# A change to a kernel

A Trainium2 kernel in raw Bass. Each change is traced through the code before it is run; then its result is given, and at the end why.

## The inputs

From the reference program:

~~~python
D_MODEL = 1024
BATCH = 1
SEQ = 256
DEPTH = 1
DEC_BATCH = 8
DEC_SEQ = 4
PAST_LEN = 2048
PAGE_SIZE = 128
A_HEADS = 8
A_HEAD_DIM = 64
A_WIDTH = A_HEADS * A_HEAD_DIM
DILATED = ((128, 1), (512, 4), (2048, 16))
WIN_MAX = max(w for w, _ in DILATED)
QB = 128
POOL_WINDOWS = (2, 4, 8, 16)
POOL_GROUPS = len(POOL_WINDOWS)
B_WIDTH = D_MODEL - A_WIDTH
POOL_GROUP_DIM = B_WIDTH // POOL_GROUPS
POOL_STATE = max(POOL_WINDOWS) - 1
MIX_IN = 3 * A_WIDTH + B_WIDTH
MIX_OUT = A_WIDTH + B_WIDTH
N_MEM = 256
X_HEADS = 4
X_HEAD_DIM = D_MODEL // X_HEADS
X_WIDTH = X_HEADS * X_HEAD_DIM
N_EXPERTS = 32
TOP_K = 4
D_FF = D_MODEL
SWIGLU_LIMIT = 7.0
SWIGLU_ALPHA = 1.702
MOE_BLOCK = 128
N_BUCKETS = 32
REL_MAX_DIST = WIN_MAX
RMS_EPS = 1e-6
NEG = -1e30
kernel_name = 'hybrid_dilated_pool_moe_decode_step'
_drawn_inputs = setup_inputs
def setup_inputs(seed: int = 0) -> dict:
    key = jax.random.key(seed)
    ks = iter(jax.random.split(key, 32))
    def nrm(shape, scale=1.0):
        return jax.random.normal(next(ks), shape, jnp.float32) * scale
    def gain(shape):
        return 1.0 + nrm(shape, 0.05)
    lb = min(WIN_MAX, PAST_LEN)
    return {
        'x_prompt': nrm((BATCH, SEQ, D_MODEL)),
        'x_sample': nrm((DEC_BATCH, DEC_SEQ, D_MODEL)),
        'cache_k_win': nrm((DEPTH, DEC_BATCH, lb, A_HEADS, A_HEAD_DIM)),
        'cache_v_win': nrm((DEPTH, DEC_BATCH, lb, A_HEADS, A_HEAD_DIM)),
        'state_pool': nrm((DEPTH, DEC_BATCH, POOL_STATE, B_WIDTH)),
        'cache_mem_k': nrm((DEPTH, DEC_BATCH, N_MEM, X_HEADS, X_HEAD_DIM)),
        'cache_mem_v': nrm((DEPTH, DEC_BATCH, N_MEM, X_HEADS, X_HEAD_DIM)),
        'mem_prompt': nrm((BATCH, N_MEM, D_MODEL)),
        'rel_bias': nrm((N_BUCKETS, A_HEADS), 0.5),
        'g_mix': gain((DEPTH, D_MODEL)),
        'w_in': nrm((DEPTH, D_MODEL, MIX_IN), D_MODEL ** -0.5),
        'w_pool': nrm((DEPTH, POOL_GROUPS, POOL_GROUP_DIM, POOL_GROUP_DIM), POOL_GROUP_DIM ** -0.5),
        'pool_scale': gain((DEPTH, B_WIDTH)),
        'w_out': nrm((DEPTH, MIX_OUT, D_MODEL), MIX_OUT ** -0.5),
        'g_mem': gain((DEPTH, D_MODEL)),
        'g_x': gain((DEPTH, D_MODEL)),
        'w_xq': nrm((DEPTH, D_MODEL, X_WIDTH), D_MODEL ** -0.5),
        'w_xk': nrm((DEPTH, D_MODEL, X_WIDTH), D_MODEL ** -0.5),
        'w_xv': nrm((DEPTH, D_MODEL, X_WIDTH), D_MODEL ** -0.5),
        'w_xo': nrm((DEPTH, X_WIDTH, D_MODEL), X_WIDTH ** -0.5),
        'g_ff': gain((DEPTH, D_MODEL)),
        'w_router': nrm((DEPTH, D_MODEL, N_EXPERTS), D_MODEL ** -0.5),
        'b_router': nrm((DEPTH, N_EXPERTS), 0.01),
        'w_gate_up': nrm((DEPTH, N_EXPERTS, D_MODEL, 2 * D_FF), D_MODEL ** -0.5),
        'b_gate_up': nrm((DEPTH, N_EXPERTS, 2 * D_FF), 0.01),
        'w_down': nrm((DEPTH, N_EXPERTS, D_FF, D_MODEL), D_FF ** -0.5),
        'b_down': nrm((DEPTH, N_EXPERTS, D_MODEL), 0.01),
        'g_final': gain((D_MODEL,)),
    }
def setup_inputs(seed=0):
    import zlib
    import numpy as np
    out = dict(_drawn_inputs(seed))
    spreads = {}
    factors = {'g_x': 3.142, 'b_gate_up': 8.0, 'b_down': 8.0}
    for name, (base, spread) in spreads.items():
        noise = np.random.default_rng([zlib.crc32(name.encode()), seed]).standard_normal(out[name].shape)
        drawn = base * np.exp(spread * noise) if base else spread * noise
        out[name] = __import__('jax').numpy.asarray(drawn.astype(out[name].dtype))
    for name, factor in factors.items():
        out[name] = (out[name] * factor).astype(out[name].dtype)
    return out
~~~

## The kernel

This version passes the check below. Parts that the changes do not touch are left out, as marked.

~~~python
import math
from contextlib import ExitStack
import concourse.bass as bass
import numpy as np
from concourse import mybir
P = 128
D = 1024
KC = D // P
SEQ, DEC_B, DEC_T = 256, 8, 4
NS = DEC_B * DEC_T
T = SEQ + NS
TOK = [(0, P), (P, P), (SEQ, NS)]
PAST = 2048
HEADS, HD = 8, 64
AW = HEADS * HD
# ... lines 16 to 41 left out
def constants():
# ... lines 43 to 51 left out
    window += [bias_rows(128 + t - r, np.where(r >= t, 0.0, NEG)) for t in range(DEC_T)]
    key_t = np.arange(NS) % DEC_T
    fresh = [bias_rows(t - key_t, 0.0) for t in range(DEC_T)]
    kb, kt = np.arange(NS)[:, None] // DEC_T, np.arange(NS)[:, None] % DEC_T
    qb, qt = np.arange(NS)[None, :] // DEC_T, np.arange(NS)[None, :] % DEC_T
    fresh_mask = np.where((kb == qb) & (kt <= qt), np.where(kt == qt, math.log(3.0), 0.0), NEG)
    first = np.array([[1.0 / min(i + 1, w) for i in range(16)] for w in POOLW])
    n = np.arange(NTAB)
    col = np.arange(AW)
    own = ((p[:, None] // 32 == p[:, None] // 8 % 4) & (p[:, None] % 8 == col[None, :] // HD)).astype(np.float32)
    diag = np.concatenate([own, (p[:, None] // 32 == np.arange(DEC_T)[None, :]).astype(np.float32)], 1)
# ... lines 63 to 79 left out
def build(nc, i, o):
    f32, bf16, u32, i32 = mybir.dt.float32, mybir.dt.bfloat16, mybir.dt.uint32, mybir.dt.int32
    ALU, ACT, AX = mybir.AluOpType, mybir.ActivationFunctionType, mybir.AxisListType
    ds = bass.ds
    ctx = ExitStack()
    with ctx:
        def sb(name, shape, dt=f32):
            return ctx.enter_context(nc.sbuf_tensor(name, shape, dt))
        def sem(name):
            return ctx.enter_context(nc.semaphore(name))
        toep_dram = nc.dram_tensor("toep_dram", (HEADS, TOEP), f32, kind="Internal").ap()
# ... lines 91 to 98 left out
        att = sb("att", [P, 10112])
# ... lines 100 to 112 left out
        kwin = [wf[:, 4608 * s:4608 * s + 4608].rearrange("p (s n) -> p s n", n=AW) for s in range(2)]
        kfirst = slimf[:, 3584:8192].rearrange("p (s n) -> p s n", n=AW)
        vwin = wf[:, 9216:13824].rearrange("p (s n) -> p s n", n=AW)
        prod = wf[:, 13824:15360].rearrange("p (s n) -> p s n", n=AW)
        prod_first = slimf[:, 512:2048].rearrange("p (s n) -> p s n", n=AW)
        pool_rows = slimf[0:NS, 2048:3072]
        cmem = [wf[:, 2048 * s:2048 * s + 2048].rearrange("p (m n) -> p m n", n=D) for s in range(8)]
        qn = att[:, 0:1536].rearrange("p (t n) -> p t n", n=AW)
        kn = att[:, 1536:3072].rearrange("p (t n) -> p t n", n=AW)
        vn = att[:, 3072:4608].rearrange("p (t n) -> p t n", n=AW)
        qkvn = att[:, 0:4608].rearrange("p (c t n) -> p c t n", c=3, n=AW)
        qT = att[:, 4608:5760].rearrange("p (c n) -> p c n", n=T)
        kT = att[:, 5760:6912].rearrange("p (c n) -> p c n", n=T)
        UP = STATE + SEQ
        uP = att[:, 6912:6912 + 4 * UP].rearrange("p (g n) -> p g n", n=UP)
        bias = att[:, 8000:10048].rearrange("p (h n) -> p h n", n=SEQ)
        mvf = mv[:, :, :].rearrange("p t n -> p (t n)")
        dT = mvf[:, 0:1152].rearrange("p (g n) -> p g n", n=T)
        US = STATE + DEC_T
# ... lines 132 to 137 left out
        before = mkTf[:, 256:384]
# ... lines 139 to 144 left out
        toep_sb = att[0:HEADS, 8000:8000 + TOEP]
        anti = hn[:, 2, 788:788 + P]
        S_ = [small[:, 128 * s:128 * s + 96].rearrange("p (k t h) -> p k t h", k=3, t=DEC_T) for s in range(2)]
        bs = att[:, 10048:10048 + 64]
        bsw = sb("bsw", [P, 3, DEC_T, HEADS])
        bfr = sb("bfr", [NS, DEC_B, DEC_T, HEADS])
        pp = sb("pp", [P, 4, DEC_T, HEADS])
        pr = sb("pr", [P, 4, DEC_T, HEADS])
        fmask = sb("fmask", [NS, NS])
        cfirst = bs.rearrange("p (g n) -> p g n", n=16)
        pscale = sb("pscale", [P, 4])
        mx = small[:, 256:288]
        gm = small[:, 288:320]
        zs = small[:, 320:352]
        zz = small[:, 352:384]
# ... lines 160 to 165 stand in the diff
        ktm = [att[:, 2048 * s:2048 * s + 2048].rearrange("p (k n) -> p k n", n=NMEM) for s in range(2)]
        QB = DEC_B * (NS + DEC_T)
        qm = att[:, 4608:4608 + KC * QB]
        xown = hn[:, 0:2, :].rearrange("p t n -> p (t n)")[:, 0:D + 16]
        px = att[:, 4096:4352]
        pxT = att[:, 4608:5120].rearrange("p (m b n) -> p m b n", m=2, n=32)
        xkept = [wf[:, 12288 + 1024 * s:13312 + 1024 * s] for s in range(2)]
        logit = att[:, 4096:4192].rearrange("p (t n) -> p t n", n=EXPERTS)
        top = att[:, 4192:4216].rearrange("p (t n) -> p t n", n=8)
        idxf = att[:, 4216:4240].rearrange("p (t n) -> p t n", n=8)
        gate = sb("gate", [P, 3, TOPK])
        hot = att[:, 4240:4624].rearrange("p (t k n) -> p t k n", k=TOPK, n=EXPERTS)
        msk = att[:, 4624:4720].rearrange("p (t n) -> p t n", n=EXPERTS)
        gmat = att[:, 4720:4816].rearrange("p (t n) -> p t n", n=EXPERTS)
        posn = att[:, 4816:4912].rearrange("p (t n) -> p t n", n=EXPERTS)
        prodr = att[:, 4912:5296].rearrange("p (t k n) -> p t k n", k=TOPK, n=EXPERTS)
        gT = att[0:EXPERTS, 5336:5336 + T]
        brow = att[0:1, 5632:5664]
        cntf = att[0:1, 5664:5665]
        table = att[:, 5760:5760 + 3 * NTAB].rearrange("p (t n) -> p t n", n=NTAB)
        expert1 = att[0:96, 6260:6260 + NTAB]
        parts = att[0:96, 6912:7936].bitcast(bf16)
        braw = att[0:96, 8000:10048]
        bdn = scr[0:EXPERTS, 0:D]
        onehot = att[:, 0:192].bitcast(bf16).rearrange("p (t n) -> p t n", n=2 * CAP)
        xe = [att[:, 8000 + 1024 * s:9024 + 1024 * s].rearrange("p (k n) -> p k n", n=2 * CAP) for s in range(2)]
        gc, uc, gu, sg = (att[:, 512 * s:512 * s + 512] for s in (1, 2, 3, 4))
        aT = att[:, 2560:3072].rearrange("p (j h n) -> p j h n", j=4, h=2)
        act_ = uc
        pick = att[0:96, 3776:3808].bitcast(bf16)
        gated = att[:, 3808:4192].rearrange("p (t n) -> p t n", n=2 * CAP)
        back = [att[:, 4240:4240 + T], att[:, 4912:4912 + T]]
# ... lines 198 to 206 left out
        TURN = 7
        bank = [ctx.enter_context(nc.psum_tensor(f"bank{b}", [P, 512], f32)) for b in range(8)]
        sx_bank = bank[7]
        jobs = []
        def add(*name):
            jobs.append(name)
# ... lines 213 to 225 left out
        for t in range(DEC_T):
            add("qb", 0, t)
# ... lines 228 to 240 left out
        add("qb", 1, 0), add("qb", 1, 1)
# ... lines 242 to 244 left out
        for b in range(1, DEC_B):
            add("qb", b, 2), add("pt", b - 1)
# ... lines 247 to 250 left out
            add("qb", b, 3), add("o", b - 1), add("s", b, 0), add("s", b, 1)
            if b + 1 < DEC_B:
                add("qb", b + 1, 0), add("qb", b + 1, 1)
# ... lines 254 to 287 left out
        add("pos", 1), add("count")
        number = {name: n for n, name in enumerate(jobs)}
        assert len(number) == len(jobs)
        bank_full = [sem(f"bank_full{b}") for b in range(TURN)]
        bank_free = [sem(f"bank_free{b}") for b in range(TURN)]
        def place(name):
            n = number[name]
            return n % TURN, n // TURN
        def take(pe, *name):
# ... lines 297 to 302 stand in the diff
            eng.wait_ge(bank_full[b], use + 1)
            return bank[b], bank_free[b]
        def read_out(eng, *name):
            b, use = place(name)
            eng.wait_ge(bank_free[b], use + 1)
        loaded = {}
        def load(eng, name, out, in_):
            eng.dma_start(out, in_).then_inc(loaded[name], 16)
# ... lines 311 to 323 left out
        late_k, late_v = sem("late_k"), sem("late_v")
# ... lines 325 to 340 left out
        zpart = sem("zpart")
        zall = sem("zall")
        prob = sem("prob")
        xs_part = sem("xs_part")
        xs_full = sem("xs_full")
        qm_in = sem("qm_in")
        xmax_in = sem("xmax_in")
        xexp = sem("xexp")
        xprob = sem("xprob")
# ... lines 350 to 355 stand in the diff
        gmats = sem("gmats")
        most_in = sem("most_in")
        stored = {n: sem(f"stored_{n}") for n in ("copies", "kv", "pool", "mk", "mv", "y")}
        dve_done = sem("dve_done")
        act_done = sem("act_done")
        pool_done = sem("pool_done")
        onehot_in, pick_in, xe_in, xg_full, gc_in, uc_in, gu_in, sg_in, a_in, at_full, at_in, y_read = (
            sem(n) for n in ("onehot_in", "pick_in", "xe_in", "xg_full", "gc_in", "uc_in", "gu_in", "sg_in", "a_in", "at_full",
# ... lines 364 to 375 left out
        KEEP = PAST - DEC_T
        pieces = []
        for b in range(DEC_B):
            for src, dst in (("cache_k_win", "k_win_sample"), ("cache_v_win", "v_win_sample")):
                for h in range(2):
                    pieces.append(tuple(ap.rearrange("s h d -> (s h d)").rearrange("(c j a n) -> c a j n", c=2, a=16, j=8)[h]
                                        for ap in (o[dst][0, b, 0:KEEP], i[src][0, b, DEC_T:PAST])))
# ... lines 383 to 390 left out
        def _(sp):
# ... lines 392 to 406 left out
            def copy(n):
                for _ in range(n):
# ... lines 409 to 426 left out
            window(kfirst, i["cache_k_win"], 0, k_in[0])
# ... lines 428 to 434 left out
            skew = bass.AP(toep_dram.tensor, 0, [[1, P], [TOEP, HEADS], [1, SEQ]])
# ... lines 436 to 438 left out
            window(kwin[1], i["cache_k_win"], 1, k_in[1])
# ... lines 440 to 445 left out
            for b in range(1, DEC_B):
                if b + 1 < DEC_B:
                    sp.wait_ge(scored, b)
                    window(kwin[(b + 1) % 2], i["cache_k_win"], b + 1, k_in[(b + 1) % 2])
# ... lines 450 to 536 left out
        def _(pool):
            step = [0]
            def link(ins):
                step[0] += 1
                ins.then_inc(pool_done, 1)
                pool.wait_ge(pool_done, step[0])
            nc.gpsimd.memset(ones[:, :], 1.0).then_inc(consts, 1)
            nc.gpsimd.memset(kfirst[:, 4:8, :], 0.0).then_inc(cleared, 1)
            pool.dma_start(o["pool_sample"][0, :, 0:STATE - DEC_T, :], i["state_pool"][0, :, DEC_T:STATE, :]).then_inc(stored["pool"], 16)
            gff_rows = i["g_all"][:, 3, :].rearrange("(b k) a -> a b k", k=KC)
            for a in range(KC):
                pool.dma_start(gff[16 * a:16 * a + 16, :], gff_rows[a], allow_slow_non_contiguous=True).then_inc(gff_in, 16)
            read_out(pool, "toep")
            pool.dma_start(toep_dram[:, :], toep_sb).then_inc(toep_out, 16)
            read_out(pool, "utp")
# ... lines 552 to 558 stand in the diff
                    for c, (kp, ks) in ((1, ("k_win_prompt", "k_win_sample")), (2, ("v_win_prompt", "v_win_sample"))):
                        read_out(pool, "qkv", 0, c), read_out(pool, "qkv", 1, c), read_out(pool, "qkv", 2)
# ... lines 561 to 568 stand in the diff
                            for h in range(2):
# ... lines 570 to 575 stand in the diff
            pool.dma_start(o["mem_v_prompt"][0, 0].rearrange("(p t) h d -> p t (h d)", p=P), mv[:, :, :]).then_inc(stored["mv"], 16)
            for s in range(3):
                pool.wait_ge(loaded[f"braw{s}"], 16)
            link(nc.gpsimd.tensor_copy(parts, braw))
            for s in (1, 2):
                link(nc.gpsimd.tensor_tensor(braw[32 * s:32 * s + 32, :], braw[32 * s:32 * s + 32, :],
                                             parts[32 * s:32 * s + 32, :], ALU.subtract))
            for s in (1, 2):
# ... lines 584 to 621 left out
        def _(act):
            A = nc.scalar.activation
            step = [0]
            def link(ins):
                step[0] += 1
                ins.then_inc(act_done, 1)
                act.wait_ge(act_done, step[0])
# ... lines 629 to 635 left out
            def rows_out(t):
                for c in range(3):
                    ps, s = product(act, "qkv", t, c)
                    A(qkvn[:, c, t, :], ps[:, :], ACT.Copy, scale=HD ** -0.5 if c == 0 else 1.0).then_inc(s, 1)
            for c in range(4):
                ps, s = product(act, "u", c)
                A(uP[:, c, STATE:UP], ps[:, 0:SEQ], ACT.Copy)
                link(A(unew[:, c, :], ps[:, SEQ:T], ACT.Copy))
                A(uS[:, c, :, STATE:US], ps[:, SEQ:T].rearrange("p (b t) -> p b t", t=DEC_T), ACT.Copy).then_inc(s, 1)
            rows_out(0)
            ps, s = product(act, "toep")
            A(toep_sb, ps[0:HEADS, 0:TOEP], ACT.Copy).then_inc(s, 1)
            ps, s = product(act, "state")
            A(uS[:, :, :, 0:STATE], ps[:, 0:480].rearrange("p (g b n) -> p g b n", g=4, n=STATE), ACT.Copy).then_inc(s, 1)
            def late_rows(win, done):
                for s in range(4):
                    ins = A(win[32 * s:32 * s + 32, 8, :], win[96:128, s, :], ACT.Copy)
                ins.then_inc(done, 1)
            def late_keys(b):
                act.wait_ge(k_in[b % 2], 64 * (b // 2 + 1))
                late_rows(kwin[b % 2] if b else kfirst, late_k)
# ... lines 657 to 662 stand in the diff
                    ps, s = product(act, name, t)
                    A(dst[:, :, t0:t0 + n], ps[:, :].rearrange("p (c n) -> p c n", n=P)[:, :, 0:n], ACT.Copy).then_inc(s, 1)
            late_keys(0)
            ps, s = product(act, "qkv", 2)
            for c in range(3):
                ins = A(qrows[NS * c:NS * c + NS, :], ps[0:NS, :], ACT.Copy, scale=HD ** -0.5)
            ins.then_inc(qrows_in, 1)
            for c in range(3):
                ins = A(qkvn[0:NS, c, 2, :], ps[NS * c:NS * c + NS, :], ACT.Copy, scale=HD ** -0.5 if c == 0 else 1.0)
            ins.then_inc(s, 1)
            ps, s = product(act, "utp")
            A(pool_rows[0:STATE, 0:512], ps[0:STATE, :], ACT.Copy).then_inc(s, 1)
            ps, s = product(act, "uts")
            A(pool_rows[:, 512:1024], ps[0:NS, :], ACT.Copy).then_inc(s, 1)
            turned_in(2), turned_in(0)
            act.wait_ge(loaded["pscale"], 16)
            for g in range(4):
                ps, s = product(act, "pool", g)
                A(tb[:, 4 + g, :], ps[:, 0:T], ACT.Copy, scale=pscale[:, g:g + 1]).then_inc(s, 1)
# ... lines 682 to 687 stand in the diff
                nk = P * (UNITS[u][1] + 1)
                act.wait_ge(summed, 2 * u + 2)
                for h in range(2):
                    A(lg[u % 2][:, h, 0:nk], lg[u % 2][:, h, 0:nk], ACT.Exp, bias=stat[:, 8 + 4 * (u % 2) + h:9 + 4 * (u % 2) + h],
                      accum_out=stat[:, 10 + 4 * (u % 2) + h:11 + 4 * (u % 2) + h]).then_inc(expd, 1)
            def unit_pt(u):
                w = 2 * P * (UNITS[u][1] + 1)
                ps, s = product(act, "pt", u)
                A(pT[u % 2].rearrange("p c n -> p (c n)")[:, 0:w], ps[:, 0:w], ACT.Copy).then_inc(s, 1)
            def unit_out(u):
                hp, qt = UNITS[u]
                ps, s = product(act, "o", u)
                A(tb[:, hp, P * qt:P * qt + P], ps[:, 0:P], ACT.Copy).then_inc(s, 1)
            def fill(name):
                kind, t, h = name
                ps, s = product(act, *name)
                if kind == "trm":
                    for c in range(4):
                        ins = A(ta[:, 4 * h + c, P * t:P * t + P], ps[:, P * c:P * c + P], ACT.Copy,
                                scale=gcol[:, 1, 4 * h + c:4 * h + c + 1])
                    ins.then_inc(s, 1)
                elif kind == "mk":
                    A(hn[:, t, 512 * h:512 * h + 512], ps[:, :], ACT.Copy).then_inc(s, 1)
                elif kind == "trmk":
                    A(mkT[:, 4 * h:4 * h + 4, P * t:P * t + P], ps[:, :].rearrange("p (c n) -> p c n", n=P), ACT.Copy).then_inc(s, 1)
                else:
                    A(mv[:, t, 512 * h:512 * h + 512], ps[:, :], ACT.Copy).then_inc(s, 1)
            def sample_exp(b):
                act.wait_ge(shifted, b + 1)
                A(pr[:, :, :, :], pp[:, :, :, :], ACT.Exp).then_inc(sexp, 1)
            def sample_out(b):
                ps, s = product(act, "pvt", b)
                c0 = SEQ + DEC_T * b
# ... lines 721 to 730 stand in the diff
                sample_exp(b - 1)
# ... lines 732 to 741 stand in the diff
            sample_out(DEC_B - 2)
            unit_out(DEC_B - 1)
            late_values(DEC_B - 1)
            sample_exp(DEC_B - 1)
            act.wait_ge(stored["mk"], 16)
            act.wait_ge(stored["pool"], 48)
            for t, (t0, n) in enumerate(TOK):
                if t == 1:
                    sample_out(DEC_B - 1)
                for part in ([("out", t, 0), ("out", t, 1)] if t < 2 else [("out", 2)]):
                    read_out(act, *part)
                root(5 + t, n, x[0:n, t, :], hn[0:n, t, :])
            def keys_in(b):
                for m in range(2):
                    ps, s = product(act, "trck", b, m, 0)
                    A(ktm[b % 2][:, 0:4, P * m:P * m + P], ps[:, :].rearrange("p (c n) -> p c n", n=P), ACT.Copy).then_inc(s, 1)
            act.wait_ge(stored["kv"], 64)
            keys_in(0), keys_in(1)
            for c in range(8):
                ps, s = product(act, "xq", c)
                A(tb[:, c, :], ps[:, 0:T], ACT.Copy, scale=XHD ** -0.5).then_inc(s, 1)
            def prompt_exp(u):
                act.wait_ge(summed, 17 + u)
                ps, _ = product(act, "xs", u)
                A(lg[u % 2][:, 0, :], ps[:, 0:256], ACT.Exp, bias=stat[:, 8 + 4 * (u % 2):9 + 4 * (u % 2)],
                  accum_out=stat[:, 10 + 4 * (u % 2):11 + 4 * (u % 2)]).then_inc(expd, 1)
                b_, _ = place(("xs", u))
                A(lg[u % 2][:, 1, :], ps[:, 256:512], ACT.Exp, bias=stat[:, 9 + 4 * (u % 2):10 + 4 * (u % 2)],
                  accum_out=stat[:, 11 + 4 * (u % 2):12 + 4 * (u % 2)]).then_inc(bank_free[b_], 1)
            def prompt_pt(u):
                ps, s = product(act, "xpt", u)
                A(pT[u % 2].rearrange("p c n -> p (c n)"), ps[:, :], ACT.Copy).then_inc(s, 1)
            def prompt_out(u):
                hp, qt = XUNITS[u]
                ps, s = product(act, "xo_", u)
                A(ta[:, 4 * hp:4 * hp + 4, P * qt:P * qt + P], ps[:, :].rearrange("p (c n) -> p c n", n=P), ACT.Copy).then_inc(s, 1)
# ... lines 778 to 790 left out
            ps, s = product(act, "xpts")
            for m in range(2):
                ins = A(pxT[:, m, :, 0:16].rearrange("p b (h t) -> p b h t", t=DEC_T),
                        ps[:, P * m:P * m + P].rearrange("p (h b t) -> p b h t", b=DEC_B, t=DEC_T), ACT.Copy)
# ... lines 795 to 797 left out
            for g in range(2):
                ps, s = product(act, "pvxt", g)
                A(ta[:, :, SEQ + 16 * g:SEQ + 16 * g + 16], ps[:, 0:128].rearrange("p (c n) -> p c n", n=16), ACT.Copy).then_inc(s, 1)
            for t in ROUTED:
                n = TOK[t][1]
                for part in ([("xo", t, 0), ("xo", t, 1)] if t < 2 else [("xo", 2)]):
                    read_out(act, *part)
                root(16 + t, n, x[0:n, t, :], hn[0:n, t, :])
                if t == 2:
                    act.wait_ge(normed, 10)
                    for c in (1, 2):
                        ins = A(hn[NS * c:NS * c + NS, 2, :], hn[0:NS, 2, :], ACT.Copy)
# ... lines 810 to 814 left out
            A(gT, bank_b[0:EXPERTS, 0:T], ACT.Copy).then_inc(gt_in, 1)
# ... lines 816 to 818 left out
            def step_(n, i, pair):
                act.wait_ge(gc_in, n + 1)
                A(sg, gc, ACT.Sigmoid, scale=1.702).then_inc(sg_in, 1)
                if i % 2:
                    act.wait_ge(back_full, pair + 1)
                    A(back[i // 2], bank_b[:, 0:T], ACT.Copy).then_inc(back_in, 1)
                act.wait_ge(at_full, n + 1)
                A(aT.rearrange("p j h n -> p (j h n)"), bank_t[:, :], ACT.Copy).then_inc(at_in, 1)
                act.wait_ge(slim_used, 8 * n + 16)
                for h in range(2):
                    ins = A(ye[i // 2][CAP * (i % 2):CAP * (i % 2) + CAP, 512 * h:512 * h + 512], bank_y[CAP * h:CAP * h + CAP, :], ACT.Copy)
# ... lines 830 to 844 left out
        def _(dve):
            V = nc.vector
            step = [0]
            def link(ins):
                step[0] += 1
                ins.then_inc(dve_done, 1)
                dve.wait_ge(dve_done, step[0])
            def inverse_root(col, n, count):
                dve.wait_ge(squares, count)
                r, v, w = stat[0:n, col:col + 1], meansq[0:n, col:col + 1], meansq[0:n, 40:41]
                V.tensor_scalar(v, v, 1.0 / D, EPS, ALU.mult, ALU.add)
                link(V.reciprocal(r, r))
                link(V.tensor_tensor(w, r, r, ALU.mult))
                link(V.tensor_tensor(w, w, v, ALU.mult))
                link(V.tensor_scalar(w, w, -0.5, 1.5, ALU.mult, ALU.add))
                link(V.tensor_tensor(r, r, w, ALU.mult))
            def norm(col, n, src, dst, count):
                inverse_root(col, n, count)
                V.tensor_scalar(dst, src, stat[0:n, col:col + 1], None, ALU.mult).then_inc(normed, 1)
            def norm_turned(t, n, count):
                norm(16 + t, n, x[0:n, t, :].rearrange("n (p k) -> n k p", k=KC), hn[0:n, t, :].rearrange("n (k p) -> n k p", p=P), count)
            def gained(name, dst, col, tiles=(0, 1, 2)):
                for t in tiles:
                    t0, n = TOK[t]
                    for h in range(2):
                        ps, s = product(dve, name, t, h)
                        V.tensor_tensor(dst[:, 4 * h:4 * h + 4, t0:t0 + n], ps[:, :].rearrange("p (c n) -> p c n", n=P)[:, :, 0:n],
                                        col[:, 4 * h:4 * h + 4].unsqueeze(2).broadcast_to([P, 4, n]), ALU.mult).then_inc(s, 1)
# ... lines 873 to 880 left out
            ps, s = product(dve, "bias_w")
            V.tensor_copy(bsw[:, :, :, :].rearrange("p k t h -> p (k t h)"), ps[:, 0:96]).then_inc(s, 1)
            ps, s = product(dve, "bias_f")
            dve.wait_ge(loaded["cfresh"], 16)
            for b in range(DEC_B):
                ins = V.tensor_tensor(bfr[:, b, :, :], ps[0:NS, 0:32].rearrange("p (t h) -> p t h", h=HEADS),
                                      fmask[:, 4 * b:4 * b + 4].unsqueeze(2).broadcast_to([NS, DEC_T, HEADS]), ALU.add)
            ins.then_inc(s, 1)
            dve.wait_ge(loaded["cfirst"], 16)
            for c in range(4):
                read_out(dve, "u", c)
            read_out(dve, "state")
            for g, w in enumerate(POOLW):
# ... lines 894 to 901 left out
                V.scalar_tensor_tensor(out=dT[:, g, 0:SEQ], in0=sp_[:, STATE:UP], scalar=1.0 / w, in1=uP[:, g, STATE:UP],
                                       op0=ALU.mult, op1=ALU.subtract)
                V.scalar_tensor_tensor(out=dT[:, g, SEQ:T].rearrange("p (b t) -> p b t", t=DEC_T), in0=ss_[:, :, STATE:US], scalar=1.0 / w,
                                       in1=uS[:, g, :, STATE:US], op0=ALU.mult, op1=ALU.subtract)
                link(V.tensor_tensor(stat[:, 40:56], sp_[:, STATE:STATE + 16], cfirst[:, g, :], ALU.mult))
# ... lines 907 to 918 left out
            def logits(u):
# ... lines 920 to 924 left out
                for h in range(2):
                    ps, s = product(dve, "s", u, h)
                    V.tensor_tensor(lg[u % 2][:, h, 0:nk], ps[:, 0:nk], bias[:, 2 * hp + h, SEQ - nk:SEQ], ALU.add).then_inc(s, 1)
                for h in range(2):
                    read_out(dve, "s", u, h)
                    c = 8 + 4 * (u % 2) + h
                    V.tensor_reduce(stat[:, c:c + 1], lg[u % 2][:, h, 0:nk], AX.X, ALU.max, negate=True).then_inc(summed, 1)
            def share(u, n, nk):
                c = 10 + 4 * (u % 2)
                link(V.reciprocal(stat[:, c:c + 2], stat[:, c:c + 2]))
                V.tensor_tensor(lg[u % 2][:, :, 0:nk], lg[u % 2][:, :, 0:nk],
                                stat[:, c:c + 2].unsqueeze(2).broadcast_to([P, 2, nk]), ALU.mult).then_inc(scaled, 1)
            def shift(b):
                dve.wait_ge(gmax, b + 1)
                s = S_[b % 2]
                V.tensor_tensor(pp[:, 0:3, :, :].rearrange("p k t h -> p k (t h)"), s.rearrange("p k t h -> p k (t h)"),
                                gm.unsqueeze(1).broadcast_to([P, 3, 32]), ALU.subtract)
# ... lines 942 to 944 left out
            def sums(b):
                dve.wait_ge(sexp, b + 1)
                V.tensor_reduce(zs, pr[:, :, :, :].rearrange("p k t h -> p (t h) k"), AX.X, ALU.add).then_inc(zpart, 1)
            def shares(b):
                dve.wait_ge(zall, b + 1)
                link(V.reciprocal(zz, zz))
                V.tensor_tensor(pr[:, :, :, :].rearrange("p k t h -> p k (t h)"), pr[:, :, :, :].rearrange("p k t h -> p k (t h)"),
                                zz.unsqueeze(1).broadcast_to([P, 4, 32]), ALU.mult).then_inc(prob, 1)
            def keep(b):
                if b:
                    b_, use = place(("pvt", b - 1))
                    dve.wait_ge(bank_full[b_], use + 1)
                else:
                    dve.wait_ge(loaded["diag"], 16)
                ps, s = product(dve, "pv", b)
                V.tensor_tensor(kept, ps[:, :], own[:, 0:AW], ALU.mult).then_inc(s, 1)
            def row(b, t):
# ... lines 962 to 974 stand in the diff
                ps, s = product(dve, "fresh", h)
# ... lines 976 to 982 stand in the diff
                read_out(dve, "fresh", h)
            largest_score(0)
            for t in range(2):
                norm(3 + t, P, hn[:, t, :], hn[:, t, :], 4 + t)
            dve.wait_ge(loaded["toep"], 16)
            for g in range(4):
                b_, use = place(("pool", g))
                dve.wait_ge(bank_full[b_], use + 1)
            logits(0)
            for b in range(1, DEC_B):
# ... lines 993 to 999 stand in the diff
                        (shift, sums, shares)[t](b - 1)
                    if b >= 2 and t == 0:
                        keep(b - 2)
                    if t == 2:
                        logits(b)
                largest_score(b)
            dve.wait_ge(expd, 2 * DEC_B)
            share(DEC_B - 1, DEC_B, P * (UNITS[DEC_B - 1][1] + 1))
# ... lines 1008 to 1012 left out
            def residual(name, t, halves=(0, 1)):
                if t < 2:
                    n = P
                    for h in halves:
                        ps, s = product(dve, name, t, h)
# ... lines 1018 to 1020 left out
                ps, s = product(dve, name, 2)
                for part in range(2):
                    for h in range(2):
                        dst = x[0:NS, 2, 512 * h:512 * h + 512]
                        g = NS * (2 * part + h)
                        ins = V.tensor_tensor(dst, dst, ps[g:g + NS, :], ALU.add)
                    if part == 0:
# ... lines 1028 to 1035 left out
            def keys_in(b):
                for m in range(2):
                    ps, s = product(dve, "trck", b, m, 1)
# ... lines 1039 to 1041 left out
            for c in range(8):
                read_out(dve, "xq", c)
                V.tensor_copy(qm[:, QB * c:QB * c + QB].rearrange("p (b n) -> p b n", b=DEC_B)[:, :, 0:DEC_T],
                              tb[:, c, SEQ:T].rearrange("p (b t) -> p b t", t=DEC_T)).then_inc(qm_in, 1)
            def xmax(u):
# ... lines 1047 to 1049 left out
                ps, _ = product(dve, "xs", u)
                c = 8 + 4 * (u % 2)
                V.tensor_reduce(stat[:, c:c + 2], ps[:, :].rearrange("p (h n) -> p h n", n=NMEM), AX.X, ALU.max, negate=True).then_inc(summed, 1)
            def xshare(u):
                read_out(dve, "xs", u)
# ... lines 1055 to 1065 left out
            V.tensor_reduce(stat[:, 40:41], sx_bank[:, 0:NMEM], AX.X, ALU.max, negate=True).then_inc(xmax_in, 1)
# ... lines 1067 to 1069 left out
            V.tensor_scalar(px, px, stat[:, 41:42], None, ALU.mult).then_inc(xprob, 1)
# ... lines 1071 to 1073 left out
            for g in range(2):
                for h in range(2):
                    ps, s = product(dve, "pvx", g, h)
                    V.tensor_tensor(xkept[g][:, 512 * h:512 * h + 512], ps[:, :], xown[:, 512 * h:512 * h + 512], ALU.mult).then_inc(s, 1)
            def largest(t):
                n = TOK[t][1]
                ps, s = product(dve, "route", t)
                V.tensor_copy(logit[0:n, t, :], ps[0:n, 0:EXPERTS]).then_inc(s, 1)
                read_out(dve, "route", t)
# ... lines 1083 to 1085 left out
                link(V.tensor_tensor(hot[0:n, t], iota[0:n, 0:EXPERTS].unsqueeze(1).broadcast_to([n, TOPK, EXPERTS]),
                                     idxf[0:n, t, 0:TOPK].unsqueeze(2).broadcast_to([n, TOPK, EXPERTS]), ALU.is_equal))
                V.tensor_reduce(msk[0:n, t, :], hot[0:n, t].rearrange("p k e -> p e k"), AX.X, ALU.add).then_inc(hots, 1)
            def slots(t):
                n = TOK[t][1]
                ps, s = product(dve, "pos", t)
                V.tensor_copy(posn[0:n, t, :], ps[0:n, 0:EXPERTS]).then_inc(s, 1)
                read_out(dve, "pos", t)
                link(V.scalar_tensor_tensor(out=table[0:n, t, 0:EXPERTS], in0=posn[0:n, t, :], scalar=FAR, in1=msk[0:n, t, :],
                                            op0=ALU.add, op1=ALU.mult))
# ... lines 1096 to 1120 left out
            ps, s = product(dve, "count")
            link(V.tensor_reduce(cntf, ps[0:1, 0:EXPERTS], AX.X, ALU.max))
# ... lines 1123 to 1125 left out
            def evac_xe(half, buf, bk=bank_x):
                V.tensor_tensor(xe[buf][:, 4 * half:4 * half + 4, :], bk[:, :].rearrange("p (k n) -> p k n", n=2 * CAP),
                                gff[:, 4 * half:4 * half + 4].unsqueeze(2).broadcast_to([P, 4, 2 * CAP]), ALU.mult).then_inc(xe_in, 1)
            dve.wait_ge(loaded["expert"], 16)
            V.tensor_scalar(pick, ones[0:96, 0:CAP], expert1[:, 0:1], None, ALU.mult).then_inc(pick_in, 1)
# ... lines 1131 to 1135 left out
            for t, (t0, n) in enumerate(TOK):
                link(V.tensor_scalar(stat[0:n, 20 + t:21 + t], top[0:n, t, 0:1], -1.0, None, ALU.mult))
# ... lines 1138 to 1144 left out
            for t, (t0, n) in enumerate(TOK):
                link(V.reciprocal(stat[0:n, 24 + t:25 + t], stat[0:n, 24 + t:25 + t]))
                link(V.tensor_scalar(gate[0:n, t, :], gate[0:n, t, :], stat[0:n, 24 + t:25 + t], None, ALU.mult))
                link(V.tensor_tensor(prodr[0:n, t], hot[0:n, t], gate[0:n, t, :].unsqueeze(2).broadcast_to([n, TOPK, EXPERTS]), ALU.mult))
                V.tensor_reduce(gmat[0:n, t, :], prodr[0:n, t].rearrange("p k e -> p e k"), AX.X, ALU.add).then_inc(gmats, 1)
            crowd = dve.value_load(most[0:1, 0:1], min_val=0, max_val=T)
            dve.sem_inc(z_read, 1)
            def add_back(pair, q, last=False):
                t, h = BACK[q]
                dve.wait_ge(z_read, 5 * (pair + 1) + q + 1)
                dve.wait_ge(z_full, 5 * (pair + 1) + q + 1)
# ... lines 1156 to 1164 left out
                if last and q in (1, 2, 4):
                    dve.wait_ge(z_read, 5 * (pair + 1) + q + 2)
                    dve.sem_inc(xsum, 1)
            def step_(n, e, i, pair):
                if i % 2:
                    for t, (t0, m) in enumerate(TOK):
                        for a in range(2):
                            ins = V.tensor_scalar(gated[0:m, t, CAP * a:CAP * a + CAP], iota[0:m, 0:CAP], table[0:m, t, ds(n + a - 1, 1)],
                                                  gmat[0:m, t, ds(e + a - 1, 1)], ALU.is_equal, ALU.mult)
                    ins.then_inc(gated_in, 1)
                else:
                    add_back(pair - 1, 0)
# ... lines 1177 to 1181 left out
                V.scalar_tensor_tensor(out=gu, in0=uc, scalar=1.0, in1=gc, op0=ALU.add, op1=ALU.mult).then_inc(gu_in, 1)
                dve.wait_ge(gu_in, n + 1)
                dve.wait_ge(sg_in, n + 1)
                V.tensor_tensor(act_.rearrange("p (j i) -> p i j", j=4), gu.rearrange("p (i j) -> p i j", j=4),
                                sg.rearrange("p (i j) -> p i j", j=4), ALU.mult).then_inc(a_in, 1)
                V.tensor_scalar(pick, ones[0:96, 0:CAP], expert1[:, ds(n + 1, 1)], None, ALU.mult).then_inc(pick_in, 1)
# ... lines 1188 to 1191 left out
                for q in ((1, 2), (3, 4))[i % 2]:
                    add_back(pair - 1, q)
# ... lines 1194 to 1196 left out
            with dve.If(crowd > CAP):
# ... lines 1198 to 1201 left out
                for q in range(5):
                    add_back(STEPS // 2 - 1, q, last=True)
            with dve.Else():
                for q in range(5):
                    add_back(EXPERTS // 2 - 1, q, last=True)
            dve.wait_ge(loaded["gfin"], 16)
            for c, t in enumerate(LAST):
                n = TOK[t][1]
                inverse_root(32 + t, n, 12 + c)
                V.scalar_tensor_tensor(out=xout[t][0:n, :], in0=x[0:n, t, :], scalar=stat[0:n, 32 + t:33 + t], in1=gfin[0:n, :],
                                       op0=ALU.mult, op1=ALU.mult).then_inc(fin, 1)
        @block.tensor
        def _(pe):
# ... lines 1215 to 1227 left out
            for t in range(3):
                read_out(pe, "tr1", t, 0), read_out(pe, "tr1", t, 1)
# ... lines 1230 to 1246 left out
            for kind in range(3):
                for t in range(DEC_T):
# ... lines 1249 to 1252 left out
            for t in range(DEC_T):
# ... lines 1254 to 1257 left out
            M(ps[0:HEADS, 0:TOEP], rb, cb[:, 0:TOEP], start=True, stop=True).then_inc(s, 1)
# ... lines 1259 to 1269 left out
            for c in range(4):
                read_out(pe, "u", c)
# ... lines 1272 to 1279 left out
            def turn_rows(t):
                t0, n = TOK[t]
                for ci, name, src in ((0, "trq", qn), (1, "trk", kn)):
                    read_out(pe, *(("qkv", t, ci) if t < 2 else ("qkv", 2)))
# ... lines 1284 to 1291 left out
            read_out(pe, "trq", 2), read_out(pe, "trk", 2)
# ... lines 1293 to 1304 left out
            def row(b, t):
                ps, s = take(pe, "qb", b, t)
                r = DEC_T * b + t
                M(ps[:, :], rowsel[:, r:r + 1].broadcast_to([96, P]), qparts, start=True, stop=True).then_inc(s, 1)
# ... lines 1309 to 1328 left out
            for t in range(2):
                read_out(pe, "trq", t), read_out(pe, "trk", t)
# ... lines 1331 to 1340 left out
            def unit_values(u):
                hp, qt = UNITS[u]
                read_out(pe, "pt", u)
# ... lines 1344 to 1349 left out
            def rows_times(name, t, left, n, t0, halves=2):
                if t == 2:
                    ps, s = take(pe, name, 2)
                    for k in range(KC // 2):
                        for part in range(2):
                            kk = k + KC // 2 * part
                            for h in range(2):
                                g = NS * (2 * part + h)
# ... lines 1358 to 1375 left out
            def fill(name):
# ... lines 1377 to 1383 left out
                elif kind in ("mk", "mv"):
                    if h == 0:
                        read_out(pe, "trm", t, 0), read_out(pe, "trm", t, 1)
# ... lines 1387 to 1392 left out
                else:
                    read_out(pe, "mk", t, h)
# ... lines 1395 to 1398 left out
            def values(b):
# ... lines 1400 to 1404 left out
                for k, kind in enumerate((2, 0, 1, 3)):
                    for t in range(DEC_T):
# ... lines 1407 to 1412 left out
            def turn_values(b):
                read_out(pe, "pv", b)
                ps, s = take(pe, "pvt", b)
                for c in range(4):
                    ins = M(ps[:, 4 * c:4 * c + 4], kept[:, P * c:P * c + P], own[:, AW:AW + DEC_T], start=True, stop=True)
# ... lines 1418 to 1441 left out
            read_out(pe, "o", DEC_B - 1)
# ... lines 1443 to 1446 left out
            read_out(pe, "pvt", DEC_B - 1)
# ... lines 1448 to 1458 left out
            for t in range(3):
                read_out(pe, "tr2", t, 0), read_out(pe, "tr2", t, 1)
# ... lines 1461 to 1467 left out
            def cross_scores(b):
                for m in range(2):
                    read_out(pe, "trck", b, m, 0), read_out(pe, "trck", b, m, 1)
# ... lines 1471 to 1492 left out
            def xvalues(u):
                hp, qt = XUNITS[u]
                read_out(pe, "xpt", u)
# ... lines 1496 to 1523 left out
            read_out(pe, "xpts")
# ... lines 1525 to 1536 left out
            for g in range(2):
                read_out(pe, "pvx", g, 0), read_out(pe, "pvx", g, 1)
# ... lines 1539 to 1545 left out
            read_out(pe, "pvxt", 1)
            round_[0] = 5
            for u in range(4):
                read_out(pe, "xo_", u)
            def route(t):
                t0, n = TOK[t]
                read_out(pe, "tr3", t, 0), read_out(pe, "tr3", t, 1)
# ... lines 1553 to 1609 left out
            for name in jobs[-TURN:]:
                read_out(pe, *name)
# ... lines 1612 to 1615 left out
            def give_back(pair, q, buf, first=False):
# ... lines 1617 to 1621 left out
                elif q == 0:
                    pe.wait_ge(back_in, pair + 1)
                    pe.wait_ge(y_read, 2 * pair + 3)
                if q != 1:
                    pe.wait_ge(z_read, 5 * (pair + 1) + max(q, 1))
# ... lines 1627 to 1633 left out
            def step_(n, i, pair, first=False):
# ... lines 1635 to 1642 left out
                for k in range(KC):
# ... lines 1644 to 1655 left out
                    if k == 3 and i % 2 == 0:
                        give_back(pair - 1, 0, buf, first)
                if i % 2:
                    pe.wait_ge(gated_in, pair + 1)
# ... lines 1660 to 1665 left out
                give_back(pair - 1, 3 if i % 2 else 1, buf, first)
# ... lines 1667 to 1670 left out
                give_back(pair - 1, 4 if i % 2 else 2, buf, first)
# ... lines 1672 to 1696 left out
_OUTS = [
    ("y_prompt", (1, SEQ, D)), ("y_sample", (DEC_B, DEC_T, D)),
    ("k_win_prompt", (1, 1, SEQ, HEADS, HD)), ("v_win_prompt", (1, 1, SEQ, HEADS, HD)),
    ("pool_prompt", (1, 1, STATE, AW)),
    ("mem_k_prompt", (1, 1, NMEM, XH, XHD)), ("mem_v_prompt", (1, 1, NMEM, XH, XHD)),
    ("k_win_sample", (1, DEC_B, PAST, HEADS, HD)), ("v_win_sample", (1, DEC_B, PAST, HEADS, HD)),
    ("pool_sample", (1, DEC_B, STATE, AW)),
# ... lines 1704 to 1707 left out
def kernel(**inputs):
# ... lines 1709 to 1717 left out
    arrays["g_final_rows"] = _np.ascontiguousarray(_np.broadcast_to(_np.asarray(inputs["g_final"]), (P, D)))
# ... lines 1719 to 1723 left out
    return tuple(r.results[0][f"out_{n}"] for n, _ in _OUTS)
~~~

## The check

Each version is built for the chip and then run in the instruction-level simulator with its race detector on. The run must end, and the outputs must be finite and agree with the reference within bounds. A version can fail by a data race, a semaphore race, a deadlock, NaN or inf, wrong values, a read of memory that it has not written, or a refusal by the build. The simulator fills memory that was never written with NaN and refuses most reads of bytes that still belong to an earlier tile.

## Change 1, to the kernel above

~~~diff
--- before.py
+++ after.py
@@ -160,6 +160,8 @@
         stat = small[:, 384:440]
         own = hn[:, 2, 0:AW + DEC_T]
         kept = wf[:, 15360:15872]
+        qsb = att[:, 6912:7936].rearrange("p (s n) -> p s n", n=AW)
+        part = att[:, 0:512].rearrange("p (t h n) -> p t h n", t=DEC_T, h=HEADS)
         qrows = slimf[0:96, 0:512]
         qparts = hn[0:96, 2, 516:772].bitcast(bf16)
         rowsel = hn[0:96, 2, 772:788].bitcast(bf16)
@@ -297,6 +299,9 @@
             b, use = place(name)
             if use:
                 pe.wait_ge(bank_free[b], use)
+                last = jobs[number[name] - TURN]
+                if last[0] == "qb":
+                    pe.wait_ge(row_copied, DEC_T * last[1] + last[2] + 1)
             return bank[b], bank_full[b]
         def product(eng, *name):
             b, use = place(name)
@@ -350,6 +355,11 @@
         parts_in = sem("parts_in")
         qrows_in = sem("qrows_in")
         qparts_in = sem("qparts_in")
+        row_copied = sem("row_copied")
+        late_prod = sem("late_prod")
+        late_summed = sem("late_summed")
+        late_half = sem("late_half")
+        late_scored = sem("late_scored")
         toph = sem("toph")
         hots = sem("hots")
         gexp = sem("gexp")
@@ -552,7 +562,25 @@
             pool.dma_start(o["pool_prompt"][0, 0], pool_rows[0:STATE, 0:512]).then_inc(stored["pool"], 16)
             read_out(pool, "uts")
             pool.dma_start(o["pool_sample"][0, :, STATE - DEC_T:STATE, :], pool_rows[:, 512:1024]).then_inc(stored["pool"], 16)
+            def late_row(b, t):
+                n = DEC_T * b + t
+                kw, pd = (kwin[b % 2], prod) if b else (kfirst, prod_first)
+                pool.wait_ge(row_copied, n + 1)
+                nc.gpsimd.tensor_tensor(pd[:, 2, :], kw[:, 8, :], qsb[:, t % 2, :], ALU.mult).then_inc(late_prod, 1)
+                pool.wait_ge(late_prod, n + 1)
+                full = pd[:, 2, :].rearrange("p (h d) -> p h d", d=HD)
+                nc.gpsimd.tensor_tensor(full[:, :, 0:32], full[:, :, 0:32], full[:, :, 32:64], ALU.add).then_inc(late_half, 1)
+                pool.wait_ge(late_half, n + 1)
+                nc.gpsimd.tensor_tensor(part[:, t, :, :], full[:, :, 0:16], full[:, :, 16:32], ALU.add).then_inc(late_scored, 1)
+            def sum_all(b):
+                pool.wait_ge(zpart, b + 1)
+                nc.gpsimd.partition_all_reduce(zz, zs, P, bass.bass_isa.ReduceOp.add).then_inc(zall, 1)
             for b in range(DEC_B):
+                pool.wait_ge(late_k, b + 1)
+                late_row(b, 0), late_row(b, 1)
+                if b:
+                    sum_all(b - 1)
+                late_row(b, 2), late_row(b, 3)
                 pool.wait_ge(scored, b + 1)
                 nc.gpsimd.partition_all_reduce(gm, mx, P, bass.bass_isa.ReduceOp.max).then_inc(gmax, 1)
                 if b == 0:
@@ -561,8 +589,6 @@
                         pool.dma_start(o[kp][0, 0].rearrange("(t p) h d -> p t (h d)", p=P), qkvn[:, c, 0:2, :]).then_inc(stored["kv"], 16)
                         pool.dma_start(o[ks][0, :, KEEP:PAST].rearrange("b t h d -> b t (h d)"),
                                        qkvn[0:NS, c, 2, :]).then_inc(stored["kv"], 16)
-                pool.wait_ge(zpart, b + 1)
-                nc.gpsimd.partition_all_reduce(zz, zs, P, bass.bass_isa.ReduceOp.add).then_inc(zall, 1)
                 if b in (3, 4):
                     if b == 3:
                         for t in range(2):
@@ -570,6 +596,7 @@
                                 read_out(pool, "mk", t, h)
                         pool.dma_start(o["mem_k_prompt"][0, 0].rearrange("(p t) h d -> p t (h d)", p=P),
                                        hn[:, 0:2, :]).then_inc(stored["mk"], 16)
+            sum_all(DEC_B - 1)
             for t in range(2):
                 for h in range(2):
                     read_out(pool, "mv", t, h)
@@ -657,6 +684,12 @@
             def late_values(b):
                 act.wait_ge(v_in, 64 * (b + 1))
                 late_rows(vwin, late_v)
+            def row_copy(b, t):
+                n = DEC_T * b + t
+                if n >= 2:
+                    act.wait_ge(late_prod, n - 1)
+                ps, _ = product(act, "qb", b, t)
+                A(qsb[:, t % 2, :], ps[:, :], ACT.Copy).then_inc(row_copied, 1)
             def turned_in(t):
                 t0, n = TOK[t]
                 for name, dst in (("trq", qT), ("trk", kT)):
@@ -682,6 +715,8 @@
             act.wait_ge(loaded["mem"], 16)
             for t in range(2):
                 root(3 + t, P, hn[:, t, :], mkTf[:, 0:D] if t == 0 else mkTf[:, D:2 * D])
+            for t in range(DEC_T):
+                row_copy(0, t)
             rows_out(1)
             turned_in(1)
             def unit_exp(u):
@@ -721,10 +756,12 @@
                 A(tb[:, 0:4, c0:c0 + DEC_T], ps[:, 0:16].rearrange("p (c t) -> p c t", t=DEC_T), ACT.Copy).then_inc(s, 1)
             unit_exp(0)
             late_keys(1)
+            row_copy(1, 0), row_copy(1, 1)
             for lot in range(2):
                 for f in FILL[0, lot]:
                     fill(f)
             for b in range(1, DEC_B):
+                row_copy(b, 2)
                 unit_pt(b - 1)
                 if b >= 2:
                     sample_out(b - 2)
@@ -732,10 +769,12 @@
                 late_values(b - 1)
                 for f in FILL[b, 0]:
                     fill(f)
+                row_copy(b, 3)
                 unit_out(b - 1)
                 unit_exp(b)
                 if b + 1 < DEC_B:
                     late_keys(b + 1)
+                    row_copy(b + 1, 0), row_copy(b + 1, 1)
                 for f in FILL[b, 1]:
                     fill(f)
             unit_pt(DEC_B - 1)
@@ -962,13 +1001,16 @@
                 kw, pd = (kwin[b % 2], prod) if b else (kfirst, prod_first)
                 ps, s = product(dve, "qb", b, t)
                 pair = kw[:, 0:8, :].rearrange("p (k s) n -> p k s n", k=2)[:, :, t, :]
-                V.tensor_tensor(pd[:, 0:2, :], pair, ps[:, :].unsqueeze(1).broadcast_to([P, 2, AW]), ALU.mult)
-                V.tensor_tensor(pd[:, 2, :], kw[:, 8, :], ps[:, :], ALU.mult).then_inc(s, 1)
+                V.tensor_tensor(pd[:, 0:2, :], pair, ps[:, :].unsqueeze(1).broadcast_to([P, 2, AW]), ALU.mult).then_inc(s, 1)
                 read_out(dve, "qb", b, t)
-                link(V.tensor_reduce(S_[b % 2][:, :, t, :], pd.rearrange("p k (h d) -> p k h d", d=HD), AX.X, ALU.add))
+                link(V.tensor_reduce(S_[b % 2][:, 0:2, t, :], pd[:, 0:2, :].rearrange("p k (h d) -> p k h d", d=HD), AX.X, ALU.add))
             def largest_score(b):
                 s = S_[b % 2]
-                link(V.tensor_tensor(s, s, bsw[:, :, :, :], ALU.add))
+                dve.wait_ge(late_scored, DEC_T * b + DEC_T)
+                V.tensor_reduce(s[:, 2, :, :], part[:, :, :, :], AX.X, ALU.add).then_inc(late_summed, 1)
+                link(V.tensor_tensor(s[:, 0:2], s[:, 0:2], bsw[:, 0:2, :, :], ALU.add))
+                dve.wait_ge(late_summed, b + 1)
+                link(V.tensor_tensor(s[:, 2], s[:, 2], bsw[:, 2, :, :], ALU.add))
                 link(V.tensor_reduce(mx, s.rearrange("p k t h -> p (t h) k"), AX.X, ALU.max))
                 V.tensor_tensor(mx[0:NS, :], mx[0:NS, :], bfr[:, b, :, :].rearrange("p t h -> p (t h)"), ALU.max).then_inc(scored, 1)
             for h in range(2):
@@ -976,7 +1018,6 @@
                 dst = bfr[:, :, :, :].rearrange("p b t (c h) -> p h c (b t)", h=2)[:, h]
                 V.tensor_tensor(dst, dst, ps[0:NS, 0:128].rearrange("p (c q) -> p c q", q=NS), ALU.add).then_inc(s, 1)
             dve.wait_ge(k_in[0], 64)
-            dve.wait_ge(late_k, 1)
             for t in range(DEC_T):
                 row(0, t)
             for h in range(2):
@@ -993,7 +1034,6 @@
                 dve.wait_ge(expd, 2 * b)
                 share(b - 1, b, P * (UNITS[b - 1][1] + 1))
                 dve.wait_ge(k_in[b % 2], 64 * (b // 2 + 1))
-                dve.wait_ge(late_k, b + 1)
                 for t in range(DEC_T):
                     row(b, t)
                     if t < 3:
~~~

### Trace

1. The hunks in order.
 - Views: `qsb` = att columns 6912:7936, two slots of 512; `part` = att columns 0:512 as [P,4,8,16].
 - `take`: an extra wait on `row_copied` when the bank's previous job is a "qb".
 - Five semaphores: `row_copied`, `late_prod`, `late_summed`, `late_half`, `late_scored`.
 - Pool: `late_row` (three tensor_tensors on `pd[:, 2, :]`, `part`) is added, and `sum_all` moves to the middle of the next batch.
 - Act: `row_copy` copies each "qb" bank to `qsb`; calls are spread through the loop.
 - DVE: `row` handles only k = 0, 1; `largest_score` reduces `part`; both `late_k` waits go.

2. Views. `qsb` lies over `uP` (6912 to 7996). `row_copy(0, 0)` stands after Act's products "utp" and "pool" 0 to 3. "utp" being full means that PE has read `uP` for it. The pool products come from `dT`, made from `uP`. PE's wait on `dT` is left out. `part` lies on `qn` tile 0. Its reader is the "trq" turn, and `turned_in(0)` precedes `row_copy(0, 0)`, which precedes `late_row(0, 0)` through `row_copied`. The K and V stores read c = 1 and 2 only. `rows_out(1)` writes columns 512:1024, clear of `part`.
 - Later users: `ktm[0]` covers 0:2048, but `keys_in` follows `sample_out(DEC_B - 1)`, which depends on batch 7's scores. `qm` ends at 4608 + 8*288 = 6912, just short of `qsb`. `parts` is written by Pool after all its late rows.

3. Does `qsb` get overwritten early? For n = 2, Act waits `late_prod` >= 1, the product that read slot 0 for n = 0. For n = 31 it waits 30, the product of n = 29, in the same slot 1. The line `act.wait_ge(late_prod, n - 1)` closes it.

4. Pool arithmetic. 64 values per head become 32, then 16, and DVE's `tensor_reduce` finishes over 16. `full` has 8*64 = 512 columns. All operands are SBUF fp32, legal on GpSimd. Each read-after-write inside a row has a wait (`late_prod`, `late_half`). The next row's multiply overwrites `pd[:, 2, :]` after the preceding row's last add read it, with no wait on `late_scored`. Each Q7 core finishes its share before starting the next instruction, and both touch the same partitions, so the read comes first.

5. The removed `late_k` waits. DVE now reads `kw[:, 0:8, :]`; the reader of row 8 is Pool, behind `pool.wait_ge(late_k, b + 1)`. Can the SP window overwrite a slot that Pool reads? For b = 2, SP waits `scored` >= 2, set by `largest_score(1)`, which waited `late_scored` >= 8, the last add of batch 1. That is ordered. Pool rewrites `part` for b + 1 only after `scored` >= b + 1, behind DVE's reduce, which `late_summed` confirms.

6. Does the cycle of engines stall?
 - b = 0: `late_row(0, 0)` needs `late_k` 1 and `row_copied` 1, both from earlier Act work. `row_copy(0, 2)` needs `late_prod` 1, and that follows.
 - b = 4: `row_copy(4, 2)` needs `late_prod` 17, from `late_row(4, 0)`, which stands before `sum_all(3)`. `sample_exp(3)` follows that copy on Act, then DVE `sums(3)`, then `sum_all(3)`, then `shares(3)`. No cycle there.
 - b = 7: the closing `sum_all(DEC_B - 1)` follows the loop and waits `zpart` 8, from the `sample_exp(7)` path.
 - Pool's wait for "mk" at b = 3 now blocks `late_row(4, 0)`. A "mk" fill placed in `FILL[4, 0]` or later would deadlock, but the table is left out. The places of the "qkv" 1 jobs among the banks are left out too. Neither can be decided here.

7. Bank reuse in `take`. DVE alone increments `bank_free`, perhaps while Act is still reading. PE then also waits for `row_copied` of DEC_T*b + t + 1, the value that this copy sets. So PE's next write to the bank comes after both readers.

8. Are the two readers of a "qb" bank ordered against each other? Act: `ps, _ = product(act, "qb", b, t)` then `A(qsb[:, t % 2, :], ps[:, :], ACT.Copy)`. DVE: `ps, s = product(dve, "qb", b, t)` then `V.tensor_tensor(pd[:, 0:2, :], pair, ps[:, :]...)`. Both wait for the same `bank_full` value.
 - Act does not wait for the bank's `bank_free`, and DVE does not wait for `row_copied`. For n = 2, Act's extra wait `late_prod` >= 1 concerns Pool's row 0, not DVE's row 2. DVE's preceding `read_out` concerns its own previous row.
 - Both read all 128 partitions and all 512 columns, so they share one bank and every quadrant. The DVE read covers 1024 output elements, a long window.
 - The Trainium skill's PSUM page states that two engines on one bank and quadrant at once raise `PSUM_COLLISION`, ScalarE read with VectorE read included, and that the readers mostly get wrong data. It asks for a semaphore guard by bank.
 - In the kernel before the change this bank had one reader. Where two engines read one bank there, as with "xs", `act.wait_ge(summed, 17 + u)` puts Act after DVE. Here nothing does, for any of the 32 rows.

9. The remaining places. `sum_all` writes `zz` after `zpart` b + 1. DVE's preceding use of `zz` is earlier in its queue than that `sums`, so `zz` is free. The score slices [P,4,8] match `bsw[:, 2]`, and each add is linked.

10. Weighing. The SBUF handoffs and PE's reuse of the banks are ordered. The fault met first is the unordered pair of reads by Act and DVE of each "qb" bank, from batch 0 on: a bank conflict, in the class of data races. The forecast rests on the check treating two reads of a bank as a conflict, as the chip does; if it does not, a pass is the likely result. A stall over the hidden fill table is a lesser possibility.

Verdict before the run: it fails with a data race (chance of passing: 36 in 100).

### Result

The version failed with a data race.

~~~text
PsumBankConflict: PSUM bank conflict (core 0): Activation READ(bank5) and the earlier DVE READ(bank5) both use PSUM bank 5, partitions 0-31, and nothing orders them: the earlier instruction is DVE instruction #89 and engine Activation is only synchronized with DVE instructions through #88.
Prior Instruction I-1647 : DVE TensorTensor wait:S[bank_full5]>=5 out=[dt.float32@slim_set+512:[[8192, 128], [1, 1024]]] in=[dt.float32@slim_set+3584:[[8192, 128], [2048, 2], [1, 512]], dt.float32@bank5_set:[[512, 128], [0, 2], [1, 512]]] op=AluOpType.mult  update:S[bank_free5]++1
Current Instruction I-860 : ACT Activation wait:S[bank_full5]>=5 out=[dt.float32@att_set+6912:[[10112, 128], [1, 512]]] in=[dt.float32@bank5_set:[[512, 128], [1, 512]], 0, 1, 0] func=ActivationFunctionType.Copy  update:S[row_copied]++1
~~~

## Trying a fix

Step 8 found this fault. In the message, bank 5 is that of row 0: Act's copy into `att_set+6912` and DVE #89 both wait only `bank_full5` >= 5. Waiting on `row_copied` in DVE's `row` orders all 32 pairs and adds no Act stall on `keep`.

~~~diff
--- before.py
+++ after.py
@@ -1000,4 +1000,5 @@
             def row(b, t):
                 kw, pd = (kwin[b % 2], prod) if b else (kfirst, prod_first)
+                dve.wait_ge(row_copied, DEC_T * b + t + 1)
                 ps, s = product(dve, "qb", b, t)
                 pair = kw[:, 0:8, :].rearrange("p (k s) n -> p k s n", k=2)[:, :, t, :]
~~~

Act increments `row_copied` once per row in order, so each DVE read follows its own copy. The new risk is a cycle: row(b, 2) needs `row_copy(b, 2)`, which needs only `late_row(b, 0)`, and `sample_exp(b - 1)` stands later; no cycle shows in printed lines. Pool's "mk" wait at b = 3 remains the likeliest second fault, since it now precedes `late_row(4, 0)` and the fill table is hidden. A pass is somewhat more likely. Chance of passing: 70 in 100.

The patched version failed with a data race.

~~~text
RaceCondition: Single-core race (core 0)
WRITE(slim) without proper synchronization with prior op READ(slim) which is Pool instruction #22, but this WRITE is only synchronized with Pool instructions through #21.
Prior Instruction I-457 :  PL TensorTensor wait:S[late_half]>=1 out=[dt.float32@att_set:[[10112, 128], [1, 128]]] in=[dt.float32@slim_set+1536:[[8192, 128], [64, 8], [1, 16]], dt.float32@slim_set+1552:[[8192, 128], [64, 8], [1, 16]]] op=AluOpType.add  update:S[late_scored]++1
Current Instruction I-459 :  PL TensorTensor wait:S[row_copied]>=2 out=[dt.float32@slim_set+1536:[[8192, 128], [1, 512]]] in=[dt.float32@slim_set+7680:[[8192, 128], [1, 512]], dt.float32@att_set+7424:[[10112, 128], [1, 512]]] op=AluOpType.mult  update:S[late_prod]++1
~~~

### A second try, on top of the first

The first fault is gone: both reads of the "qb" banks are now ordered, and a race that it hid shows. Pool #22 is the last add of `late_row(0, 0)`, which reads `slim_set+1536`, that is `pd[:, 2, :]` of `prod_first` (512 + 2 * 512). The current instruction, the multiply of `late_row(0, 1)`, writes those 512 columns after waiting only `row_copied` >= 2, so it is synchronized with Pool through #21, the half add that `late_half` confirmed. Step 4 argued that queue order on the same partitions suffices; the check wants a completion wait. The change increments `late_scored` but Pool never waits for it. A wait for n + 1 at the end of `late_row` closes every following row, in `prod` as in `prod_first`.

~~~diff
--- before.py
+++ after.py
@@ -573,4 +573,5 @@
                 pool.wait_ge(late_half, n + 1)
                 nc.gpsimd.tensor_tensor(part[:, t, :, :], full[:, :, 0:16], full[:, :, 16:32], ALU.add).then_inc(late_scored, 1)
+                pool.wait_ge(late_scored, n + 1)
             def sum_all(b):
                 pool.wait_ge(zpart, b + 1)
~~~

The add of row n raises `late_scored` to n + 1, so the next multiply starts only after that read has completed. The wait depends on Pool's own preceding instruction alone and cannot add a cycle. Act's slots, DVE's score views and `part` have waits that reach their last readers. What remains is the hidden fill table behind Pool's "mk" wait, and the views over `att` whose other users are left out; a pass is likelier than not. Chance of passing: 76 in 100.

The patched version passed the check.

The pass confirms that ordering the two "qb" reads and waiting on `late_scored` end both reported races; the patched version was not run on a chip. Act's and DVE's reads of a row no longer overlap, and `sum_all(b - 1)` also waits for row (b, 1)'s last add. "which needs only `late_row(b, 0)`" is false: `row_copy(b, 2)` also needs `bank_full` and Act's earlier queue. The guessed "mk" stall did not occur.

## Why change 1 failed

The deciding rule, on the skill's PSUM page, is that two engines on one bank and quadrant must be ordered, reads against reads included. Before the change only DVE read a bank while it held a "qb" product.

The second rule is the check's: on Pool, too, a write over bytes that an earlier Pool instruction reads must be ordered after that instruction's completion by a wait, direct or through another engine, or by an explicit drain. Before the change DVE wrote all of `pd`, and `link(V.tensor_reduce(...))` waited for its reader.

A chip would be harmed whenever the bank reads overlap (not run): the page reports `PSUM_COLLISION` and mostly wrong data for ScalarE and VectorE reads together.

The trace in hindsight. The forecast was right, decided by step 8. Read as saying that no row's two reads are ordered, its "Here nothing does, for any of the 32 rows" is too wide, and so is step 10's "of each "qb" bank". For t = 2 and b from 1 to 7, `row_copy(b, 2)` stands before `sample_exp(b - 1)` on Act's in-order queue, and DVE's `sums(b - 1)` waits `sexp` >= b before `row(b, 2)`. Those seven rows are ordered, Act first; row (0, 0), the reported one, is not.

Step 4's conclusion that Pool needs no wait on `late_scored` failed in the first try's run, and with it the SBUF half of step 10's "The SBUF handoffs and PE's reuse of the banks are ordered". Step 4 argued from the order within one Q7 core; the check asks for a completion wait. Both Pool instructions cover all 128 partitions from partition 0, so each core reads and then rewrites only its own partitions; for this pair the wait on `late_scored` meets the check's rule, and no harm on a chip is shown without it.

Step 6 left two doubts on unprinted tables. The patched version keeps those job positions and Pool's "mk" wait, and its run ended, which settles them for the simulator.

To carry over. When a second engine is given an access to a PSUM bank and quadrant that another engine already uses, check that a semaphore orders the two accesses, reads included; waiting on the same full signal does not. When work moves to another engine, check that the waits which protected its scratch buffer move with it.
